# A change to a kernel

A Trainium2 kernel in Tile. Each change is traced through the code before it is run; then its result is given, and at the end why.

## The inputs

From the reference program:

~~~python
D_MODEL = 1024
BATCH = 1
SEQ = 256
DEPTH = 2
HEAD_DIM = 64
A_HEADS = 8
B_HEADS = 4
C_HEADS = 4
A_WIDTH = A_HEADS * HEAD_DIM
B_WIDTH = B_HEADS * HEAD_DIM
C_WIDTH = C_HEADS * HEAD_DIM
MIX_WIDTH = A_WIDTH + B_WIDTH + C_WIDTH
MOBA_BLOCK = 256
MOBA_TOPK = 3
MOBA_QCHUNK = 128
RET_CHUNK = 256
MLSTM_CHUNK = 128
PAD_MULT = 256
CONV_K = 4
RMS_EPS = 1e-6
HEAD_NORM_EPS = 1e-5
ROPE_BASE = 10000.0
SPLIT_SIZES = [A_WIDTH] * 4 + [B_WIDTH] * 4 + [C_WIDTH] * 5 + [C_HEADS, C_HEADS]
N_IN = sum(SPLIT_SIZES)
kernel_name = "hymba_style_moba_retention_mlstm_trunk"
_drawn_inputs = setup_inputs
def setup_inputs(seed: int = 0) -> dict:
    key = jax.random.key(seed)
    ks = jax.random.split(key, 12)
    f32 = jnp.float32
    x = jax.random.normal(ks[0], (BATCH, SEQ, D_MODEL), f32)
    norm_w = 1.0 + 0.02 * jax.random.normal(ks[1], (DEPTH, D_MODEL), f32)
    w_in = jax.random.normal(ks[2], (DEPTH, D_MODEL, N_IN), f32) * D_MODEL ** -0.5
    conv_w = jax.random.normal(ks[3], (DEPTH, CONV_K, 2 * C_WIDTH), f32) * CONV_K ** -0.5
    conv_b = 0.02 * jax.random.normal(ks[4], (DEPTH, 2 * C_WIDTH), f32)
    i_bias = 0.1 * jax.random.normal(ks[5], (DEPTH, C_HEADS), f32)
    f_bias = jnp.linspace(3.0, 6.0, C_HEADS, dtype=f32)[None, :] + 0.1 * jax.random.normal(ks[6], (DEPTH, C_HEADS), f32)
    gate_bias = jnp.concatenate([i_bias, f_bias], axis=-1)
    ret_norm_w = 1.0 + 0.02 * jax.random.normal(ks[7], (DEPTH, B_WIDTH), f32)
    mlstm_norm_w = 1.0 + 0.02 * jax.random.normal(ks[8], (DEPTH, C_WIDTH), f32)
    w_out = jax.random.normal(ks[9], (DEPTH, MIX_WIDTH, D_MODEL), f32) * MIX_WIDTH ** -0.5
    final_norm_w = 1.0 + 0.02 * jax.random.normal(ks[10], (D_MODEL,), f32)
    return {"x": x, "norm_w": norm_w, "w_in": w_in, "conv_w": conv_w, "conv_b": conv_b,
            "gate_bias": gate_bias, "ret_norm_w": ret_norm_w, "mlstm_norm_w": mlstm_norm_w,
            "w_out": w_out, "final_norm_w": final_norm_w}
def setup_inputs(seed=0):
    import zlib
    import numpy as np
    out = dict(_drawn_inputs(seed))
    spreads = {}
    factors = {'conv_b': 5.166, 'ret_norm_w': 5.813, 'mlstm_norm_w': 7.318, 'final_norm_w': 2.912}
    for name, (base, spread) in spreads.items():
        noise = np.random.default_rng([zlib.crc32(name.encode()), seed]).standard_normal(out[name].shape)
        drawn = base * np.exp(spread * noise) if base else spread * noise
        out[name] = __import__('jax').numpy.asarray(drawn.astype(out[name].dtype))
    for name, factor in factors.items():
        out[name] = (out[name] * factor).astype(out[name].dtype)
    return out
~~~

## The kernel

This version passes the check below. Parts that the changes do not touch are left out, as marked.

~~~python
import math
from contextlib import ExitStack
import numpy as np
import concourse.bass as bass
import concourse.tile as tile
from concourse import mybir
from concourse._compat import with_exitstack
F32 = mybir.dt.float32
F32R = mybir.dt.float32r
AF = mybir.ActivationFunctionType
OP = mybir.AluOpType
AX = mybir.AxisListType
S = 256
D_ = 1024
EPS = 1e-6
KT = 8
DEPTH = 2
HD = 64
AQ, AK, AV, AG = 0, 512, 1024, 1536
BQ, BK, BV, BG = 2048, 2304, 2560, 2816
CQ, CK, CV, CO, CG, CI = 3072, 3328, 3584, 3840, 4096, 4352
def _r(base, n):
    return np.arange(base, base + n)
def _wide(name, cols):
    return [(name + "_0", cols, 0, 4), (name + "_1", cols, 4, 8)]
CHUNKS = [
# ... lines 27 to 40 left out
OUT_ROWS = [768, 512, 0, 256]
W_SIZES = [(k1 - k0) * len(c) for _, c, k0, k1 in CHUNKS] + [2048] * 4
W_OFFS = np.concatenate([[0], np.cumsum(W_SIZES)]).tolist()
W_TOTAL = W_OFFS[-1]
P_NW, P_CW, P_CB, P_GB, P_YW = 0, 16, 48, 56, 72
P_N = 72 + 8
T_ID, T_DIST, T_COS, T_SIN, T_QS, T_MC, T_DEC = 0, 128, 512, 768, 1024, 1028, 1412
T_1 = 1028
T_N = 2948
# ... lines 50 to 60 left out
    e1 = np.arange(128, 256)[None, :] - 128 - p[:, None]
# ... lines 62 to 74 left out
    def __init__(self):
        self.time = None
        self.waiters = []
class Thread:
    def __init__(self, gen, prio, t, seq):
        self.gen, self.prio, self.t, self.seq = gen, prio, t, seq
        self.req = None
        self.src = None
        self.floor = 0.0
    def at(self, t):
        self.floor = max(self.floor, t)
class Sched:
    LAT = 230.0
    SELF = {"pe": 0.0, "dve": 130.0, "act": 130.0, "pool": 130.0, "sp": 0.0}
    def __init__(self):
        self.free = {"pe": 4300.0, "act": 2000.0, "dve": 1400.0, "pool": 3000.0, "sp": 1900.0}
        self.live = []
        self.pools = {}
        self.n = 0
        self.log = None
        self.cur = None
    def pool(self, tag, tiles):
        self.pools[tag] = [[(t, 0.0) for t in tiles], []]
    def spawn(self, gen, prio, t=0.0):
        if self.cur is not None:
            t = max(t, self.cur.t + (self.LAT if self.cur.src else 0.0), self.cur.floor)
        th = Thread(gen, prio, t, self.n)
        self.n += 1
        self.step(th, None)
        return th
    def step(self, th, val):
        was, self.cur = self.cur, th
        self._step(th, val)
        self.cur = was
    def _step(self, th, val):
        while True:
# ... lines 111 to 129 left out
            elif req[0] == "acq":
                have, queue = self.pools[req[1]]
                if not have:
                    queue.append(th)
                    return
                val, t = have.pop(0)
                th.at(t)
    def set(self, ev, t):
        ev.time = t
        ws, ev.waiters = ev.waiters, []
        for th in ws:
            th.at(t)
            self.step(th, th.t)
    def release(self, tag, tile_, t):
        have, queue = self.pools[tag]
        if queue:
            th = queue.pop(0)
            th.at(t)
            self.step(th, tile_)
        else:
            have.append((tile_, t))
    def run(self):
        while self.live:
            best = None
            for th in self.live:
                alt = None
                for way in th.req[1:]:
                    eng, cost, fn, after = way
                    if after is not None:
                        ready = after
                    elif th.src is None:
                        ready = th.t
                    else:
                        ready = th.t + (self.SELF[eng] if th.src == eng else self.LAT)
                    if after is None:
                        ready = max(ready, th.floor)
                    start = max(self.free.get(eng, 0.0), ready)
# ... lines 167 to 170 left out
                if best is None or key < best[0]:
                    best = (key, th, alt[2])
            (start, _, _), th, (eng, cost, fn, after) = best
            self.live.remove(th)
            ins = fn()
# ... lines 176 to 181 left out
def _n(ap):
    n = 1
    for s in ap.shape[1:]:
        n *= s
    return n
@with_exitstack
def trunk(ctx: ExitStack, tc: tile.TileContext, xp: bass.AP, w: bass.AP, fn: bass.AP,
          tab: bass.AP, out: bass.AP):
    nc = tc.nc
    cp = ctx.enter_context(tc.tile_pool(name="cp", bufs=1))
    pp = ctx.enter_context(tc.tile_pool(name="pp", bufs=1, space=bass.MemoryType.PSUM))
    ctx.enter_context(tc.manual_schedule())
    sc = Sched()
    def sb_tile(shape, name, dt=F32):
        return cp.tile(shape, dt, name=name)
    def sb_pool(tag, n, shape, dt=F32):
        sc.pool(tag, [sb_tile(shape, f"{tag}{i}", dt) for i in range(n)])
    def op(eng, cost, fn, after=None):
        return ("op", (eng, cost, fn, after))
    def isap(a):
        return isinstance(a, bass.AP)
    def V(name, out, *a, after=None, fast=False, **k):
        n = _n(a[0]) if name == "tensor_reduce" else _n(out)
        cost = n / (1.92 if fast else 0.96) + 69
        if name in ("tensor_scalar", "scalar_tensor_tensor"):
            cost += 61 * (isap(a[1]) + (isap(a[2]) if name == "tensor_scalar" else 0))
        if name == "tensor_tensor_reduce":
            cost = n / 1.3
        if name == "reciprocal":
            cost = 6.4 * n + 69
        return op("dve", cost, lambda: getattr(nc.vector, name)(out, *a, **k), after)
    def A(out, in_, func, after=None, table=False, **k):
        cost = _n(out) / 1.2 + 80 + 93 * sum(isap(v) for v in k.values())
        if func == AF.Ln or table:
            cost += 1283
        return op("act", cost, lambda: nc.scalar.activation(out, in_, func, **k), after)
    def CP(out, in_, fast=True):
        return A(out, in_, AF.Copy) + V("tensor_copy", out, in_, fast=fast)[1:]
    def G(cost, fn, after=None):
        return op("pool", cost, fn, after)
    def M(out, a, b, start, stop, after=None):
        n = _n(b)
        if a.dtype == F32R:
            cost = max(107.0, n / 2.4) + 3
        else:
            cost = 2 * max(107.0, n * 2 / 2.4 / 1.0) + 3
        return op("pe", cost, lambda: nc.tensor.matmul(out, a, b, start=start, stop=stop, skip_group_check=True),
                  after)
    def TR(out, in_, idn=None):
        idn = ident if idn is None else idn
        return op("pe", 110.0, lambda: nc.tensor.transpose(out, in_, idn))
    def D(cost, out, in_):
        return op("sp", cost, lambda: nc.sync.dma_start(out, in_))
    def wait(ev):
        return ("wait", ev)
    def prio(p):
        return ("prio", p)
    def acq(tag):
        return ("acq", tag)
    px = sb_tile([128, P_N + KT * S], "px")
    pr = px[:, :P_N]
    x = px[:, P_N:].rearrange("p (k t) -> p k t", t=S)
    tb = sb_tile([128, T_N], "tb")
    ident = tb[:, T_ID:T_ID + 128]
    ones = sb_tile([128, 2], "ones")
    ones4 = sb_tile([4, S], "ones4")
    mhalf = sb_tile([128, 16], "mhalf")
    va = sb_tile([128, 2, 8, 65], "va")
    vc = sb_tile([128, 2, 4, 65], "vc")
    vb = sb_tile([128, 2, 4, HD], "vb")
    cpad = sb_tile([128, 4, 3 + S], "cpad")
    xh = sb_tile([128, KT, S], "xh", F32R)
    xl = sb_tile([128, KT, S], "xl", F32R)
    yh = sb_tile([128, KT, S], "yh", F32R)
    yl = sb_tile([128, KT, S], "yl", F32R)
    sel = sb_tile([64, 4, 128], "sel", F32R)
    ub = sb_tile([64, 384], "ub", F32R)
    cu = sb_tile([4, 384], "cu")
    gi = sb_tile([4, 2, S], "gi")
    on_a = sb_tile([128, 2, 512], "on_a")
    on_b = sb_tile([128, 2, 256], "on_b")
    hc = sb_tile([128, 2, 256], "hc")
    rrow = sb_tile([128, S], "rrow")
    cr = sb_tile([128, S], "cr")
    sr = sb_tile([128, S], "sr")
    small = sb_tile([128, 448], "small")
    used = [0]
    def tiny(*shape):
        n = int(np.prod(shape))
        a = small[:, used[0]:used[0] + n]
        used[0] += n
        if len(shape) == 2:
            a = a.rearrange("p (a b) -> p a b", b=shape[1])
        elif len(shape) == 3:
            a = a.rearrange("p (a b c) -> p a b c", b=shape[1], c=shape[2])
        return a
    NW = len(W_SIZES)
    NL = DEPTH * NW
    sb_pool("raw", 3, [128, 2112])
    sb_pool("hi", 3, [128, 2112], F32R)
    sb_pool("lo", 3, [128, 2112], F32R)
    sb_pool("t512", 6, [128, 512])
    sb_pool("st", 9, [128, 512], F32R)
    sb_pool("sb", 4, [128, 384])
    sb_pool("et", 3, [128, 2, 384])
    sc.pool("pj", [pp.tile([128, 512], F32, name=f"pj{i}") for i in range(4)])
    sc.pool("mx", [pp.tile([128, 512], F32, name=f"mx{i}") for i in range(4)])
    nc.vector.memset(ones, 1.0)
    nc.scalar.activation(ones[:, 1:2], ones[:, 0:1], AF.Exp)
    nc.vector.memset(ones4, 1.0)
    nc.vector.memset(mhalf, -0.5)
    nc.gpsimd.memset(va, 1.0)
    nc.gpsimd.memset(vc, 1.0)
    nc.gpsimd.memset(cpad, 0.0)
    dummy = sc.pools["sb"][0][0][0]
    nc.vector.memset(dummy, 0.0)
    for _ in range(2):
        nc.tensor.matmul(sc.pools["mx"][0][3][0][:, :384], dummy[:, :128], dummy, start=True, stop=True)
    evs = {}
    def E(*key):
        if key not in evs:
            evs[key] = Event()
        return evs[key]
    raws, his, los = {}, {}, {}
    at_chunk = [0]
    b2 = lambda a: a.rearrange("p (a t) -> p a t", a=2)
    def loader():
        for i in range(NL):
            l, c = divmod(i, NW)
            n = W_SIZES[c]
            o = l * W_TOTAL + W_OFFS[c]
            if i == 1:
                continue
            t = yield acq("raw")
            raws[i] = t
            if i < 2:
                if i == 0:
                    t1 = yield acq("raw")
                    raws[1] = t1
                    for a, b in ((0, 1), (1, 2), (2, 4), (4, 6), (6, 8)):
                        o1, o2 = P_N + a * S if a else 0, P_N + b * S
                        e = yield D((o2 - o1) * 512 / 360.0, px[:, o1:o2], xp[:, o1:o2])
                        for k in range(a, b):
                            sc.set(E("x0", k), e + 1100)
                        for m in range(2):
                            e = yield D((b - a) * 364, (t, t1)[m][:, a * 256:b * 256],
                                        w[:, o + m * 2048 + a * 256:o + m * 2048 + b * 256])
                            for k in range(a, b):
                                sc.set(E("rawk", m, k), e + 1100)
                continue
            m = 2 if i == 2 else 1
            for j in range(m):
                a, b = j * n // m, (j + 1) * n // m
                e = yield D((b - a) * 512 / 360.0, t[:, a:b], w[:, o + a:o + b])
                for q in range(2 * j // m, 2 * (j + 1) // m):
                    sc.set(E("raw", i, q), e + 1100)
            if i == 2:
                e = yield D(1500, tb[:, :T_1], tab[:, :T_1])
                sc.set(E("tab"), e + 1100)
            if i == 4:
                e = yield D(3500, tb[:, T_1:], tab[:, T_1:])
                sc.set(E("tab2"), e + 1100)
        sc.spawn(last_in(), 2)
    def split_x(l, k):
        wk = pr[:, P_NW + l * 8 + k:P_NW + l * 8 + k + 1]
        yield A(xh[:, k, :], x[:, k, :], AF.Copy, scale=wk)
        t = yield V("scalar_tensor_tensor", xl[:, k, :], x[:, k, :], wk, xh[:, k, :].bitcast(F32),
                    op0=OP.mult, op1=OP.subtract)
        sc.set(E("x", l, k), t)
    def first_x(k):
        yield wait(E("x0", k))
        yield from split_x(0, k)
    def first_w(m, k):
        yield wait(E("rawk", m, k))
        a = slice(k * 256, (k + 1) * 256)
        yield A(his[m][:, a], raws[m][:, a], AF.Copy)
        t = yield V("tensor_tensor", los[m][:, a], raws[m][:, a], his[m][:, a].bitcast(F32), op=OP.subtract)
        sc.set(E("wk", m, k), t)
    def splitter():
# ... lines 361 to 367 left out
        for m in range(2):
            for k in range(KT):
                yield wait(E("wk", m, k))
            sc.release("raw", raws.pop(m), E("wk", m, KT - 1).time)
        for i in range(2, NL):
            n = W_SIZES[i % NW]
# ... lines 374 to 378 left out
            for j, (a, b) in enumerate(cut):
                yield wait(E("raw", i, j))
                t = yield A(h[:, a:b], raws[i][:, a:b], AF.Copy)
                ts_.append(t)
            for j, (a, b) in enumerate(cut):
                t = yield V("tensor_tensor", lo[:, a:b], raws[i][:, a:b], h[:, a:b].bitcast(F32),
                            op=OP.subtract, after=ts_[j])
                sc.set(E("w", i, j), t)
            sc.release("raw", raws.pop(i), t)
    def split_prio():
        return 0 if len(his) and max(his) <= at_chunk[0] + 1 else 6
    def norm(l):
        ss = None
        for k in range(0, KT, 2):
            for z in (k, k + 1):
                yield wait(E("x0", z) if l == 0 else E("res", l - 1, z))
            sq = yield acq("t512")
            yield A(sq, x[:, k:k + 2, :].rearrange("p a t -> p (a t)"), AF.Square)
            if ss is None:
                ss = sq
            else:
                e = yield V("tensor_tensor", ss, ss, sq, op=OP.add)
                sc.release("t512", sq, e)
        yield V("tensor_tensor", ss[:, :256], ss[:, :256], ss[:, 256:], op=OP.add)
        p = yield acq("mx")
        for b in range(2):
            e = yield M(p[:, b:b + 1], ss[:, b * 128:(b + 1) * 128], ones[:, 0:1], b == 0, True)
        sc.release("t512", ss, e)
        ms = tiny(2)
        yield V("tensor_scalar", ms, p[:, 0:2], 1.0 / D_, EPS, op0=OP.mult, op1=OP.add)
        rs = tiny(2)
        yield G(630, lambda: nc.gpsimd.tensor_tensor(rs, ms, mhalf[:, :2], op=OP.pow))
        yield wait(E("tab"))
        for b in range(2):
            yield TR(p[:, 128 + b * 128:256 + b * 128], rs[:, b:b + 1].to_broadcast([128, 128]))
        rh = tiny(2)
        yield V("tensor_scalar", rh, rs, 0.5, None, op0=OP.mult)
        e = yield A(rrow, p[:, 128:384], AF.Copy)
        sc.release("mx", p, e)
        norms[l] = (rs, rh)
        sc.set(E("rs", l), e)
        yield prio(2)
        yield V("tensor_tensor", cr, tb[:, T_COS:T_COS + S], rrow, op=OP.mult)
        e = yield V("tensor_tensor", sr, tb[:, T_SIN:T_SIN + S], rrow, op=OP.mult)
        sc.set(E("cs", l), e)
# ... lines 424 to 439 left out
    def last_add(b, j, c0, c1, p):
        yield wait(E("xt", b))
        xv = last["x"][:, b, c0:c1]
        yield V("tensor_tensor", xv, xv, p[:, :c1 - c0], op=OP.add)
        sq = yield acq("t512")
        e = yield A(sq[:, :c1 - c0], xv, AF.Square, accum_out=ssq[:, b, j:j + 1])
        sc.release("t512", sq, e)
        sc.set(E("ss", b, j), e)
        if (b, j) == (1, 1):
            yield wait(E("ss", b, 2))
        e = yield V("tensor_tensor", xv, xv, last["f"][:, c0:c1], op=OP.mult)
        sc.set(E("fx", b, j), e)
# ... lines 452 to 466 left out
    def last_out(b, c0, c1, rs):
        xv = last["x"][:, b, c0:c1]
        yield A(xv, xv, AF.Copy, scale=rs) + V("tensor_scalar", xv, xv, rs, None, op0=OP.mult, fast=True)[1:]
        yield D((c1 - c0) * 512 / 360.0, out[b * 128:(b + 1) * 128, c0:c1], xv)
    norms = {}
    def project():
        for l in range(DEPTH):
# ... lines 474 to 540 left out
            def outmm(i, ch, r, d):
# ... lines 542 to 544 left out
                o = p[:, n * 256:(n + 1) * 256]
                c_ = slice(d * 128, (d + 1) * 128)
                first = (i, r) == (ws_[0][0], 0)
                last = (i, r) == (ws_[3][0], 1)
                yield wait(E("w", i, r))
                yield wait(E("y", l, ch + r))
                yield M(o, h[:, r, c_], yh[:, ch + r, :], first and n == 0, False)
                yield M(o, h[:, r, c_], yl[:, ch + r, :], False, False)
                e = yield M(o, lo[:, r, c_], yh[:, ch + r, :], False, last)
                return e
            for part in (ws_[:2], ws_[2:]):
                at_chunk[0] = part[-1][0]
                if part[0] is ws_[2]:
                    sc.spawn(norm(l + 1), -1)
                for i, _ in part:
                    yield wait(E("w", i, 0))
                for ds_, tag in groups:
# ... lines 562 to 565 left out
                    for i, ch in part:
                        for r in range(2):
                            for d in ds_:
                                e = yield from outmm(i, ch, r, d)
                    if part[0] is ws_[2]:
                        sc.spawn(resid(l, ds_, acc[ds_[0]][0], tag), -1, e)
                for i, _ in part:
                    sc.release("hi", his.pop(i), e)
                    sc.release("lo", los.pop(i), e)
    def resid(l, ks, p, tag):
        a, b = ks[0], ks[-1] + 1
        e = yield V("tensor_tensor", x[:, a:b, :], x[:, a:b, :],
                    p[:, :(b - a) * 256].rearrange("p (a t) -> p a t", t=S), op=OP.add)
        sc.release(tag, p, e)
        for k in ks:
            sc.set(E("res", l, k), e)
        for k in ks:
            yield from split_x(l + 1, k)
    def out_last(base):
        l = DEPTH - 1
        ws_ = [(base + len(CHUNKS) + j, OUT_ROWS[j] // 128) for j in range(4)]
        acc = {}
        for part in (0, 1):
            pw = ws_[2 * part:2 * part + 2]
            at_chunk[0] = pw[-1][0]
            for b in range(2):
# ... lines 592 to 594 left out
                for j, (c0, c1) in enumerate(cuts):
# ... lines 596 to 598 left out
                    o = p[:, :c1 - c0]
                    bs = slice(b * 128, (b + 1) * 128)
                    for n, (i, ch) in enumerate(pw):
                        h = his[i][:, :2048].rearrange("p (r c) -> p r c", r=2)
                        lo = los[i][:, :2048].rearrange("p (r c) -> p r c", r=2)
                        for r in range(2):
                            yield wait(E("w", i, r))
                            yield wait(E("y", l, ch + r))
                            yield M(o, yh[:, ch + r, bs], h[:, r, c0:c1], part + n + r == 0, False)
                            yield M(o, yh[:, ch + r, bs], lo[:, r, c0:c1], False, False)
                            e = yield M(o, yl[:, ch + r, bs], h[:, r, c0:c1], False, part + n + r == 3)
                    if part:
                        sc.spawn(last_add(b, j, c0, c1, p), -1, e)
            for i, _ in pw:
                sc.release("hi", his.pop(i), e)
                sc.release("lo", los.pop(i), e)
    def row(a):
        return rrow.unsqueeze(1).to_broadcast([128, 2, S])
    def evac_aqk(l, name, p):
        yield wait(E("rs", l))
        t = yield acq("t512")
        if name[1] == "q":
            yield wait(E("tab"))
            for u in range(2):
                j = T_QS + 2 * int(name[2]) + u
                e = yield V("scalar_tensor_tensor", b2(t)[:, u], b2(p)[:, u], tb[:, j:j + 1], rrow, op0=OP.mult,
                            op1=OP.mult)
        else:
            e = yield V("tensor_tensor", b2(t), b2(p), row(0), op=OP.mult)
        sc.release("pj", p, e)
        yield prio(2)
        yield from (stack_w if name[1] == "q" else stack_m)(l, name, t)
        if name[1] == "k":
            g = int(name[2])
            yield wait(E("qk", l, f"aq{g}"))
            box = [0]
            for u in range(2):
                sc.spawn(pair_a(l, g, u, box), 2)
    bufs = {}
    up, dn_ = slice(0, 64), slice(64, 128)
    def stack_w(l, name, t):
        a = yield acq("st")
        b = yield acq("st")
        yield CP(a[up], t[up])
        e = yield CP(b[dn_], t[dn_])
        yield V("tensor_tensor", a[dn_], t[up], a[up].bitcast(F32), op=OP.subtract)
        e = yield V("tensor_tensor", b[up], t[dn_], b[dn_].bitcast(F32), op=OP.subtract)
        sc.release("t512", t, e)
        bufs[l, name] = (a, b)
        sc.set(E("qk", l, name), e)
    def stack_m(l, name, t):
        a = yield acq("st")
        b = yield acq("st")
        c = yield acq("st")
        e1 = yield CP(c, t)
        yield CP(a[up], t[up])
        yield CP(b[dn_], t[dn_])
        yield CP(a[dn_], t[up])
        e0 = yield CP(b[up], t[dn_])
        e = yield V("tensor_tensor", c, t, c.bitcast(F32), op=OP.subtract, after=e1)
        sc.release("t512", t, max(e, e0))
        bufs[l, name] = (a, b, c)
        sc.set(E("qk", l, name), max(e, e0))
    def drop(l, names, t):
        for n in names:
            for b in bufs.pop((l, n)):
                sc.release("st", b, t)
    def dots(p, w_, m_, u, hh, cuts, after=None):
        wv, mv, lv = b2(w_[hh]), b2(m_[hh]), b2(m_[2])
        half = (up, dn_)[hh]
        for o, ws_, ms in cuts:
            yield M(p[:, o], wv[:, u, ws_], mv[:, u, ms], True, False, after=after)
            yield M(p[:, o], wv[half, u, ws_], lv[half, u, ms], False, True, after=after)
    QK_CUTS = ((slice(0, 128), slice(0, 128), slice(0, 128)), (slice(128, 384), slice(128, 256), slice(0, 256)))
    KQ_CUTS = ((slice(0, 256), slice(0, 128), slice(0, 256)), (slice(256, 384), slice(128, 256), slice(128, 256)))
    def evac_av(l, name, ps):
        yield wait(E("rs", l))
        rs, rh = norms[l]
        for b in range(2):
            e = yield A(va[:, b, :, 0:HD], ps[b].rearrange("p (h e) -> p h e", e=HD), AF.Copy, scale=rs[:, b:b + 1])
            sc.release("pj", ps[b], e)
        sc.set(E("va", l), e)
    def pair_a(l, g, u, box):
        rs, rh = norms[l]
        et = yield acq("et")
        done = [Event(), Event()]
        for hh in range(2):
            sc.spawn(head_a(l, g, u, hh, et, done[hh]), 2)
        yield wait(done[0])
        yield wait(done[1])
        box[0] += 1
        if box[0] == 2:
            drop(l, (f"aq{g}", f"ak{g}"), done[1].time)
        yield wait(E("va", l))
        po = yield acq("mx")
        pv = po[:, :260].rearrange("p (b h e) -> p b h e", b=2, h=2)
        for hh in range(2):
            h = 4 * g + 2 * u + hh
            yield M(pv[:, 0, hh, :], et[:, hh, 0:128], va[:, 0, h, :], True, True)
            yield M(pv[:, 1, hh, :], et[:, hh, 128:256], va[:, 0, h, :], True, False)
            e = yield M(pv[:, 1, hh, :], et[:, hh, 256:384], va[:, 1, h, :], False, True)
        sc.release("et", et, e)
        rv = tiny(2, 2)
        yield V("reciprocal", rv, pv[:, :, :, HD])
        yield V("tensor_tensor", rv, rv, rh.unsqueeze(2).to_broadcast([128, 2, 2]), op=OP.mult)
        c0 = (4 * g + 2 * u) * HD
        e = yield V("tensor_tensor", on_a[:, :, c0:c0 + 128].rearrange("p b (h e) -> p b h e", e=HD),
                    pv[:, :, :, 0:HD], rv.unsqueeze(3).to_broadcast([128, 2, 2, HD]), op=OP.mult)
        sc.release("mx", po, e)
        sc.set(E("ona", l, 2 * g + u), e)
    def head_a(l, g, u, hh, et, done):
        h = 4 * g + 2 * u + hh
        s_ = yield acq("mx")
        yield from dots(s_, bufs[l, f"aq{g}"], bufs[l, f"ak{g}"], u, hh, QK_CUTS)
        sb = yield acq("sb")
        yield wait(E("tab"))
        m = tiny(2)
        f = 0.125 * 2.0 ** -(h + 1)
        for j, c in enumerate((slice(0, 128), slice(128, 384))):
            e = yield V("tensor_tensor_reduce", sb[:, c], s_[:, c], tb[:, T_DIST:T_DIST + 384][:, c], scale=1.0,
                        scalar=-3e38, op0=OP.add, op1=OP.max, accum_out=m[:, j:j + 1])
        sc.release("mx", s_, e)
        yield V("tensor_scalar", m, m, -f, None, op0=OP.mult)
        yield A(sb[:, 0:128], sb[:, 0:128], AF.Exp, scale=f, bias=m[:, 0:1])
        yield A(sb[:, 128:384], sb[:, 128:384], AF.Exp, scale=f, bias=m[:, 1:2])
        pt = yield acq("mx")
        for j in range(3):
            e = yield TR(pt[:, j * 128:(j + 1) * 128], sb[:, j * 128:(j + 1) * 128])
        sc.release("sb", sb, e)
        e = yield A(et[:, hh, :], pt[:, :384], AF.Copy)
        sc.release("mx", pt, e)
        sc.set(done, e)
    def evac_cqk(l, name, p):
        t = 0 if name == "cq" else 2
        yield wait(E("rs", l))
        if l:
            yield wait(E("conv", l - 1, name))
        e = yield V("tensor_tensor", cpad[:, t:t + 2, 3:], b2(p), row(0), op=OP.mult)
        sc.release("pj", p, e)
        yield prio(2)
        z = yield acq("t512")
        zv = b2(z)
        for u in range(2):
            o = P_CW + l * 16 + (t + u) * 4
            ob = P_CB + l * 4 + t + u
            yield A(zv[:, u], cpad[:, t + u, 3:], AF.Identity, scale=pr[:, o + 3:o + 4], bias=pr[:, ob:ob + 1])
            for j in (2, 1, 0):
                e = yield V("scalar_tensor_tensor", zv[:, u], cpad[:, t + u, j:j + S], pr[:, o + j:o + j + 1], zv[:, u],
                            op0=OP.mult, op1=OP.add)
        sc.set(E("conv", l, name), e)
        th = yield acq("t512")
        yield A(th, z, AF.Tanh, scale=0.5)
        e = yield V("scalar_tensor_tensor", th, th, 1.0, z, op0=OP.add, op1=OP.mult)
        sc.release("t512", z, e)
        yield from (stack_w if name == "ck" else stack_m)(l, name, th)
    def evac_cv(l, name, ps):
        yield wait(E("rs", l))
        rs, rh = norms[l]
        gt = tiny(2, 8)
        for b in range(2):
            e = yield V("scalar_tensor_tensor", gt[:, b], ps[b][:, 256:264], rs[:, b:b + 1],
                        pr[:, P_GB + l * 8:P_GB + l * 8 + 8], op0=OP.mult, op1=OP.add)
        for b in range(2):
            e2 = yield A(vc[:, b, :, 0:HD], ps[b][:, :256].rearrange("p (h e) -> p h e", e=HD), AF.Copy,
                         scale=rs[:, b:b + 1], after=e)
            sc.release("pj", ps[b], max(e, e2))
        yield prio(2)
        sc.set(E("vc", l), e2)
        f_ = gt[:, :, 4:8]
        ab, ge, gu, gl, gd, gr = [tiny(2, 4) for _ in range(6)]
        yield V("scalar_tensor_tensor", ab, f_, -1.0, f_, op0=OP.mult, op1=OP.max)
        yield A(ge, ab, AF.Exp, scale=-1.0)
        yield V("tensor_scalar", gu, ge, 1.0, None, op0=OP.add)
        yield A(gl, gu, AF.Ln)
        yield V("scalar_tensor_tensor", gd, gu, -1.0, ge, op0=OP.add, op1=OP.subtract)
        yield V("reciprocal", gr, gu)
        yield V("tensor_tensor", gd, gd, gr, op=OP.mult)
        yield V("tensor_tensor", gl, gl, gd, op=OP.subtract)
        yield V("scalar_tensor_tensor", f_, f_, 0.0, gl, op0=OP.min, op1=OP.subtract)
        pm = yield acq("mx")
        pg = b2(pm[:4, :])
        for a in range(2):
            for b in range(2):
                yield TR(pg[:, a, b * 128:(b + 1) * 128], gt[:, b, a * 4:a * 4 + 4])
        if l:
            yield wait(E("ubfree", l - 1))
        e = yield V("tensor_copy", gi, pg)
        sc.release("mx", pm, e)
        cb, ca = gi[:, 1], gi[:, 0]
        yield V("tensor_tensor_scan", cb, ones4, gi[:, 1], 0.0, op0=OP.mult, op1=OP.add)
        yield V("tensor_tensor", ca, gi[:, 0], cb, op=OP.subtract)
        yield V("tensor_tensor_scan", cu[:, :S], ca, ca, 0.0, op0=OP.max, op1=OP.max)
        yield V("tensor_copy", cu[:, S:], cu[:, 128:S], fast=True)
        yield V("tensor_copy", ub[0:4, :], cu, fast=True)
        e = yield V("tensor_tensor", ub[32:36, :], cu, ub[0:4, :].bitcast(F32), op=OP.subtract)
        sc.set(E("ub", l), e)
        yield V("tensor_tensor", cb, cb, cu[:, :S], op=OP.add)
        pm = yield acq("mx")
        pq = pm[:, :16].rearrange("p (a b h) -> p a b h", a=2, b=2)
        for a, src in ((0, ca), (1, cb)):
            for b in range(2):
                yield TR(pq[:, a, b], src[:, b * 128:(b + 1) * 128], ident[:4, :4])
        at = tiny(2, 2, 4)
        e = yield V("tensor_copy", at[:, 0], pq[:, 0])
        e2 = yield A(at[:, 1], pq[:, 1], AF.Exp, scale=-1.0, table=True)
        sc.release("mx", pm, max(e, e2))
        norms["at", l] = at
        yield wait(E("qk", l, "cq"))
        yield wait(E("qk", l, "ck"))
        box = [0]
        for u in range(2):
            sc.spawn(pair_c(l, u, box), 2, e2)
    def pair_c(l, u, box):
        at = norms["at", l]
        et = yield acq("et")
        done = [Event(), Event()]
        for hh in range(2):
            sc.spawn(head_c(l, u, hh, et, done[hh]), 2)
        yield wait(done[0])
        yield wait(done[1])
        box[0] += 1
        if box[0] == 2:
            drop(l, ("cq", "ck"), done[1].time)
            sc.set(E("ubfree", l), done[1].time)
        po = yield acq("mx")
        pv = po[:, :260].rearrange("p (b h e) -> p b h e", b=2, h=2)
        for hh in range(2):
            h = 2 * u + hh
            yield M(pv[:, 0, hh, :], et[:, hh, 0:128], vc[:, 0, h, :], True, True)
            yield M(pv[:, 1, hh, :], et[:, hh, 128:256], vc[:, 0, h, :], True, False)
            e = yield M(pv[:, 1, hh, :], et[:, hh, 256:384], vc[:, 1, h, :], False, True)
        sc.release("et", et, e)
        dn = tiny(2, 2)
# ... lines 832 to 836 left out
        e = yield V("tensor_tensor", hc[:, :, u * 128:(u + 1) * 128].rearrange("p b (h e) -> p b h e", e=HD),
                    pv[:, :, :, 0:HD], dn.unsqueeze(3).to_broadcast([128, 2, 2, HD]), op=OP.mult)
        sc.release("mx", po, e)
        sc.set(E("hc", l, u), e)
    def head_c(l, u, hh, et, done):
        h = 2 * u + hh
        at = norms["at", l]
        yield wait(E("sel"))
        pu = yield acq("mx")
        yield M(pu[:, :384], sel[:, h, :], ub, True, True)
        wt = yield acq("sb")
        e = yield V("tensor_tensor", wt, pu[:, :384], tb[:, T_MC:T_MC + 384], op=OP.add)
        sc.release("mx", pu, e)
        yield A(wt[:, 0:256], wt[:, 0:256], AF.Exp, scale=-1.0, bias=at[:, 0, 0, h:h + 1])
        e = yield A(wt[:, 256:384], wt[:, 256:384], AF.Exp, scale=-1.0, bias=at[:, 0, 1, h:h + 1])
        s_ = yield acq("mx")
        yield from dots(s_, bufs[l, "ck"], bufs[l, "cq"], u, hh, KQ_CUTS, e - 700)
        e = yield V("scalar_tensor_tensor", et[:, hh, :], s_[:, :384], 1.0 / 32.0, wt, op0=OP.mult, op1=OP.mult)
        sc.release("mx", s_, e)
        sc.release("sb", wt, e)
        sc.set(done, e)
    def evac_bqk(l, name, p):
# ... lines 859 to 861 left out
        for c in range(4):
            d = c ^ 1
            e0 = yield A(sw[d * 32:(d + 1) * 32, :], p[c * 32:(c + 1) * 32, :], AF.Copy)
        r_ = yield acq("t512")
        e = yield V("tensor_tensor", b2(r_), b2(p), cr.unsqueeze(1).to_broadcast([128, 2, S]), op=OP.mult)
        sc.release("pj", p, e)
        yield prio(2)
        yield V("tensor_tensor", b2(sw), b2(sw), sr.unsqueeze(1).to_broadcast([128, 2, S]), op=OP.mult)
        e = yield V("tensor_tensor", r_, r_, sw, op=OP.add)
        sc.release("t512", sw, e)
        yield from (stack_w if name == "bk" else stack_m)(l, name, r_)
# ... lines 873 to 875 left out
    def group_b(l):
# ... lines 877 to 883 left out
        for u in range(2):
            yield wait(done[u])
            et = bufs.pop((l, "eb", u))
            for hh in range(2):
                h = 2 * u + hh
                yield M(pv[:, 0, h, :], et[:, hh, 0:128], vb[:, 0, h, :], True, True)
                yield M(pv[:, 1, h, :], et[:, hh, 128:256], vb[:, 0, h, :], True, False)
                e = yield M(pv[:, 1, h, :], et[:, hh, 256:384], vb[:, 1, h, :], False, True)
            sc.release("et", et, e)
        drop(l, ("bq", "bk"), done[1].time)
        e = yield from head_norm(b2(pb), rh, on_b, pb)
        sc.set(E("onb", l), e)
    def pair_b(l, u, done):
        et = yield acq("et")
        for hh in range(2):
            h = 2 * u + hh
            s_ = yield acq("mx")
            yield from dots(s_, bufs[l, "bk"], bufs[l, "bq"], u, hh, KQ_CUTS)
            e = yield V("tensor_tensor", et[:, hh, :], s_[:, :384], tb[:, T_DEC + h * 384:T_DEC + (h + 1) * 384],
                        op=OP.mult)
            sc.release("mx", s_, e)
        bufs[l, "eb", u] = et
        sc.set(done, e)
    def evac_bv(l, name, ps):
        yield wait(E("rs", l))
        rs, rh = norms[l]
        for b in range(2):
            e = yield A(vb[:, b], ps[b][:, :256].rearrange("p (h e) -> p h e", e=HD), AF.Copy, scale=rs[:, b:b + 1])
        sc.set(E("vb", l), e)
        th = yield acq("t512")
        for b in range(2):
            e = yield A(th[:, b * 256:(b + 1) * 256], ps[b][:, 256:], AF.Tanh, scale=rh[:, b:b + 1])
            sc.release("pj", ps[b], e)
        yield prio(2)
        yield wait(E("hc", l, 0))
        yield wait(E("hc", l, 1))
        e = yield V("scalar_tensor_tensor", hc, b2(th), 1.0, hc, op0=OP.add, op1=OP.mult)
        sc.release("t512", th, e)
        e = yield from head_norm(hc, rh, hc, None)
        sc.set(E("onc", l), e)
    def head_norm(src, rh, on, bank):
        g = [128, 8, HD]
        hv = src.rearrange("p b (h e) -> p (b h) e", e=HD)
        ov = on.rearrange("p b (h e) -> p (b h) e", e=HD)
        st = tiny(8)
        yield V("tensor_reduce", st, hv, axis=AX.X, op=OP.add)
        yield V("tensor_scalar", st, st, 1.0 / HD, None, op0=OP.mult)
        e = yield V("tensor_tensor", ov, hv, st.unsqueeze(2).to_broadcast(g), op=OP.subtract)
        if bank is not None:
            sc.release("mx", bank, e)
# ... lines 934 to 936 left out
        vs = tiny(8)
        e = yield V("tensor_reduce", vs, sv, axis=AX.X, op=OP.add)
        sc.release("t512", sq, e)
        yield V("tensor_scalar", vs, vs, 1.0 / HD, 1e-5, op0=OP.mult, op1=OP.add)
        yield G(1600, lambda: nc.gpsimd.tensor_tensor(vs, vs, mhalf[:, :8], op=OP.pow))
        yield V("tensor_tensor", vs.rearrange("p (b h) -> p b h", b=2), vs.rearrange("p (b h) -> p b h", b=2),
                rh.unsqueeze(2).to_broadcast([128, 2, 4]), op=OP.mult)
        e = yield V("tensor_tensor", ov, ov, vs.unsqueeze(2).to_broadcast(g), op=OP.mult)
        return e
    def evac_gate(l, name, ps):
# ... lines 947 to 954 left out
        for b in range(2):
            th = yield acq("t512")
            y.append(th)
            yield A(th, ps[b], AF.Tanh, scale=rh[:, b:b + 1])
            e = yield V("scalar_tensor_tensor", th, th, 1.0, ps[b], op0=OP.add, op1=OP.mult)
            sc.release("pj", ps[b], e)
        yield prio(2)
        for ev in need:
            yield wait(ev)
        for j, (on, _) in enumerate(halves):
            js = slice(j * 256, (j + 1) * 256)
            for b in range(2):
                e = yield V("tensor_tensor", y[b][:, js], y[b][:, js], on[:, b, :], op=OP.mult)
            sc.spawn(y_out(l, y, j, halves[j][1], done := Event()), 1, e)
            if j == 0:
                first = done
        yield wait(first)
        yield wait(done)
        for t in y:
            sc.release("t512", t, max(first.time, done.time))
    def y_out(l, y, j, ch, done):
        q = yield acq("mx")
        for t in range(2):
            for b in range(2):
                e = yield TR(q[:, t * 256 + b * 128:t * 256 + (b + 1) * 128],
                             y[b][:, j * 256 + t * 128:j * 256 + (t + 1) * 128])
        sc.set(done, e)
        for t in range(2):
            qt = q[:, t * 256:(t + 1) * 256]
            if ch < 4:
                yield A(yh[:, ch + t, :], qt, AF.Copy)
                e = yield V("tensor_tensor", yl[:, ch + t, :], qt, yh[:, ch + t, :].bitcast(F32), op=OP.subtract)
            else:
                wt = pr[:, P_YW + l * 4 + ch - 4 + t:P_YW + l * 4 + ch - 3 + t]
                yield A(yh[:, ch + t, :], qt, AF.Copy, scale=wt)
                e = yield V("scalar_tensor_tensor", yl[:, ch + t, :], qt, wt, yh[:, ch + t, :].bitcast(F32),
                            op0=OP.mult, op1=OP.subtract)
            sc.set(E("y", l, ch + t), e)
        sc.release("mx", q, e)
    EVAC = {"aq": evac_aqk, "ak": evac_aqk, "av": evac_av, "cq": evac_cqk, "ck": evac_cqk, "cv": evac_cv,
            "bq": evac_bqk, "bk": evac_bqk, "bv": evac_bv, "cg": evac_gate, "ag": evac_gate}
    def consts():
        yield wait(E("tab2"))
        g = [64, 4, 128]
        yield V("tensor_tensor", sel, ident[:64, 0:4].unsqueeze(2).to_broadcast(g),
                ident[:64, 32:36].unsqueeze(2).to_broadcast(g), op=OP.add)
        e = yield A(ub, tb[:64, T_MC:T_MC + 384], AF.Copy, scale=0.0)
        sc.set(E("sel"), e)
    sc.spawn(loader(), 0)
    sc.spawn(norm(0), -1)
    sc.spawn(splitter(), split_prio)
    sc.spawn(consts(), 2)
    sc.spawn(project(), 5)
    sc.run()
def kernel(x, norm_w, w_in, conv_w, conv_b, gate_bias, ret_norm_w, mlstm_norm_w, w_out, final_norm_w):
    import concourse.bacc as _bacc
    import concourse.tile as _tile
    from concourse.bass_utils import run_bass_kernel_spmd as _run
    f = lambda a: np.asarray(a, dtype=np.float32)
    x, w_in, w_out = f(x), f(w_in), f(w_out)
    xT = x[0].T.reshape(KT, 128, S).transpose(1, 0, 2).reshape(128, KT * S)
    w = np.empty((128, DEPTH * W_TOTAL), np.float32)
    par = np.zeros((128, P_N), np.float32)
    for l in range(DEPTH):
        for c, (_, cols, k0, k1) in enumerate(CHUNKS):
            o = l * W_TOTAL + W_OFFS[c]
            w[:, o:o + W_SIZES[c]] = w_in[l][k0 * 128:k1 * 128, cols].reshape(k1 - k0, 128, -1).transpose(1, 0, 2).reshape(128, -1)
        for j, r in enumerate(OUT_ROWS):
            o = l * W_TOTAL + W_OFFS[len(CHUNKS) + j]
            w[:, o:o + 2048] = w_out[l][r:r + 256].reshape(2, 128, D_).transpose(1, 0, 2).reshape(128, -1)
        par[:, P_NW + 8 * l:P_NW + 8 * l + 8] = f(norm_w)[l].reshape(8, 128).T
        par[:, P_CW + 16 * l:P_CW + 16 * l + 16] = (
            f(conv_w)[l].reshape(4, 4, 128).transpose(2, 1, 0).reshape(128, 16))
        par[:, P_CB + 4 * l:P_CB + 4 * l + 4] = f(conv_b)[l].reshape(4, 128).T
        par[:, P_GB + 8 * l:P_GB + 8 * l + 8] = f(gate_bias)[l][None, :]
        par[:, P_YW + 4 * l:P_YW + 4 * l + 2] = f(ret_norm_w)[l].reshape(2, 128).T
        par[:, P_YW + 4 * l + 2:P_YW + 4 * l + 4] = f(mlstm_norm_w)[l].reshape(2, 128).T
    fn = np.ascontiguousarray(np.broadcast_to(f(final_norm_w), (128, D_)))
    ins = {"xp": np.concatenate([par, xT], 1), "w": w, "fn": fn, "tab": _tables()}
    nc = _bacc.Bacc("TRN2", target_bir_lowering=False, num_devices=1)
    args = [nc.dram_tensor(n, a.shape, mybir.dt.from_np(a.dtype), kind="ExternalInput").ap() for n, a in ins.items()]
    args.append(nc.dram_tensor("out", (S, D_), F32, kind="ExternalOutput").ap())
    with _tile.TileContext(nc) as tc:
# ... lines 1038 to 1041 left out
~~~

## The check

Each version is built for the chip and then run in the instruction-level simulator with its race detector on. The run must end, and the outputs must be finite and agree with the reference within bounds. A version can fail by a data race, a semaphore race, a deadlock, NaN or inf, wrong values, a read of memory that it has not written, or a refusal by the build. The simulator fills memory that was never written with NaN and refuses most reads of bytes that still belong to an earlier tile. Tile gives a tile its slot at its first write; tiles of one tag take their slots in the order in which the code first writes them, while other ready work may be reordered; a deadlock over slots is found when the kernel is built.

## Change 1, to the kernel above

~~~diff
--- before.py
+++ after.py
@@ -244,7 +244,6 @@
     tb = sb_tile([128, T_N], "tb")
     ident = tb[:, T_ID:T_ID + 128]
     ones = sb_tile([128, 2], "ones")
-    ones4 = sb_tile([4, S], "ones4")
     mhalf = sb_tile([128, 16], "mhalf")
     va = sb_tile([128, 2, 8, 65], "va")
     vc = sb_tile([128, 2, 4, 65], "vc")
@@ -254,8 +253,8 @@
     xl = sb_tile([128, KT, S], "xl", F32R)
     yh = sb_tile([128, KT, S], "yh", F32R)
     yl = sb_tile([128, KT, S], "yl", F32R)
-    sel = sb_tile([64, 4, 128], "sel", F32R)
-    ub = sb_tile([64, 384], "ub", F32R)
+    sel = sb_tile([128, 4, 128], "sel", F32R)
+    ub = sb_tile([128, 384], "ub", F32R)
     cu = sb_tile([4, 384], "cu")
     gi = sb_tile([4, 2, S], "gi")
     on_a = sb_tile([128, 2, 512], "on_a")
@@ -281,18 +280,22 @@
     sb_pool("hi", 3, [128, 2112], F32R)
     sb_pool("lo", 3, [128, 2112], F32R)
     sb_pool("t512", 6, [128, 512])
-    sb_pool("st", 9, [128, 512], F32R)
+    sb_pool("st", 7, [128, 512], F32R)
+    sb_pool("zu", 2, [128, 512], F32R)
+    sb_pool("zd", 2, [128, 512], F32R)
     sb_pool("sb", 4, [128, 384])
     sb_pool("et", 3, [128, 2, 384])
     sc.pool("pj", [pp.tile([128, 512], F32, name=f"pj{i}") for i in range(4)])
     sc.pool("mx", [pp.tile([128, 512], F32, name=f"mx{i}") for i in range(4)])
     nc.vector.memset(ones, 1.0)
     nc.scalar.activation(ones[:, 1:2], ones[:, 0:1], AF.Exp)
-    nc.vector.memset(ones4, 1.0)
     nc.vector.memset(mhalf, -0.5)
     nc.gpsimd.memset(va, 1.0)
     nc.gpsimd.memset(vc, 1.0)
     nc.gpsimd.memset(cpad, 0.0)
+    for tag, half in (("zu", slice(64, 128)), ("zd", slice(0, 64))):
+        for t, _ in sc.pools[tag][0]:
+            nc.gpsimd.memset(t[half].bitcast(F32), 0.0)
     dummy = sc.pools["sb"][0][0][0]
     nc.vector.memset(dummy, 0.0)
     for _ in range(2):
@@ -649,26 +652,26 @@
     def stack_m(l, name, t):
         a = yield acq("st")
         b = yield acq("st")
-        c = yield acq("st")
-        e1 = yield CP(c, t)
-        yield CP(a[up], t[up])
-        yield CP(b[dn_], t[dn_])
+        c = yield acq("zu")
+        d = yield acq("zd")
+        e1 = yield CP(a[up], t[up])
+        e2 = yield CP(b[dn_], t[dn_])
         yield CP(a[dn_], t[up])
         e0 = yield CP(b[up], t[dn_])
-        e = yield V("tensor_tensor", c, t, c.bitcast(F32), op=OP.subtract, after=e1)
+        yield V("tensor_tensor", c[up], t[up], a[up].bitcast(F32), op=OP.subtract, after=e1)
+        e = yield V("tensor_tensor", d[dn_], t[dn_], b[dn_].bitcast(F32), op=OP.subtract, after=e2)
         sc.release("t512", t, max(e, e0))
-        bufs[l, name] = (a, b, c)
+        bufs[l, name] = (a, b, c, d)
         sc.set(E("qk", l, name), max(e, e0))
     def drop(l, names, t):
         for n in names:
-            for b in bufs.pop((l, n)):
-                sc.release("st", b, t)
+            for tag, b in zip(("st", "st", "zu", "zd"), bufs.pop((l, n))):
+                sc.release(tag, b, t)
     def dots(p, w_, m_, u, hh, cuts, after=None):
-        wv, mv, lv = b2(w_[hh]), b2(m_[hh]), b2(m_[2])
-        half = (up, dn_)[hh]
+        wv, mv, lv = b2(w_[hh]), b2(m_[hh]), b2(m_[2 + hh])
         for o, ws_, ms in cuts:
             yield M(p[:, o], wv[:, u, ws_], mv[:, u, ms], True, False, after=after)
-            yield M(p[:, o], wv[half, u, ws_], lv[half, u, ms], False, True, after=after)
+            yield M(p[:, o], wv[:, u, ws_], lv[:, u, ms], False, True, after=after)
     QK_CUTS = ((slice(0, 128), slice(0, 128), slice(0, 128)), (slice(128, 384), slice(128, 256), slice(0, 256)))
     KQ_CUTS = ((slice(0, 256), slice(0, 128), slice(0, 256)), (slice(256, 384), slice(128, 256), slice(128, 256)))
     def evac_av(l, name, ps):
@@ -785,7 +788,7 @@
         e = yield V("tensor_copy", gi, pg)
         sc.release("mx", pm, e)
         cb, ca = gi[:, 1], gi[:, 0]
-        yield V("tensor_tensor_scan", cb, ones4, gi[:, 1], 0.0, op0=OP.mult, op1=OP.add)
+        yield V("tensor_tensor_scan", cb, ones[0:4, 0:1].to_broadcast([4, S]), gi[:, 1], 0.0, op0=OP.mult, op1=OP.add)
         yield V("tensor_tensor", ca, gi[:, 0], cb, op=OP.subtract)
         yield V("tensor_tensor_scan", cu[:, :S], ca, ca, 0.0, op0=OP.max, op1=OP.max)
         yield V("tensor_copy", cu[:, S:], cu[:, 128:S], fast=True)
@@ -995,10 +998,10 @@
             "bq": evac_bqk, "bk": evac_bqk, "bv": evac_bv, "cg": evac_gate, "ag": evac_gate}
     def consts():
         yield wait(E("tab2"))
-        g = [64, 4, 128]
-        yield V("tensor_tensor", sel, ident[:64, 0:4].unsqueeze(2).to_broadcast(g),
-                ident[:64, 32:36].unsqueeze(2).to_broadcast(g), op=OP.add)
-        e = yield A(ub, tb[:64, T_MC:T_MC + 384], AF.Copy, scale=0.0)
+        g = [128, 4, 128]
+        yield V("tensor_tensor", sel, ident[:, 0:4].unsqueeze(2).to_broadcast(g),
+                ident[:, 32:36].unsqueeze(2).to_broadcast(g), op=OP.add)
+        e = yield A(ub, tb[:, T_MC:T_MC + 384], AF.Copy, scale=0.0)
         sc.set(E("sel"), e)
     sc.spawn(loader(), 0)
     sc.spawn(norm(0), -1)
~~~

### Trace

1. Hunks in order.
   - `ones4` ([4,256]) is dropped, with its memset and its one reader.
   - `sel` and `ub` grow from 64 to 128 partitions.
   - Pool `st` goes from 9 to 7 tiles. New pools `zu` and `zd` hold 2 tiles each of [128,512] F32R.
   - GpSimd memsets write 0 to rows 64-127 of the `zu` tiles and rows 0-63 of the `zd` tiles, through `bitcast(F32)`.
   - `stack_m` takes a, b, c (`zu`) and d (`zd`), and makes two half subtractions.
   - `drop` zips tags. `dots` uses `m_[2 + hh]` over all 128 rows.
   - The scan reads `ones[0:4, 0:1].to_broadcast([4, S])`.
   - `consts` fills 128 rows of `sel` and `ub`.

2. Space: does it still fit?
   - Bytes per partition: px 8512, tb 11792, ones 8, mhalf 64, va 4160, vc 2080, vb 2048, cpad 4144; running sum 32808.
   - xh, xl, yh, yl add 32768: 65576. sel 2048, ub 1536, cu 1536, gi 2048: 72744. on_a 4096, on_b 2048, hc 2048: 80936. rrow, cr, sr 3072 and small 1792: 85800.
   - raw, hi, lo are nine tiles of 8448, or 76032: 161832. t512 12288: 174120. st 14336, zu 4096, zd 4096: 196648. sb 6144, et 9216: 212008.
   - Padding to 32 bytes adds 24 for `ones`, 16 for `cpad` and 16 for `tb`: 212064.
   - The Trainium skill's SBUF page gives about 208 KiB usable on trn2, which is 212992. That leaves 928 bytes; with `ones4` kept it would be 213088, over the limit. The listed tiles fit. `last_in` and `last_norm` are partly left out, so tiles made there are not visible.

3. Who reads `ones4` now?
   - The only printed reader was the scan. Its replacement reads column 0 of `ones`.
   - `nc.vector.memset(ones, 1.0)` writes both columns, and the activation overwrites only `ones[:, 1:2]` with e. Column 0 stays 1.0.
   - The scan is cb = 1*cb + f, as before. The step-0 source starts at partition 0, as `gi` does. `rs[:, b:b + 1].to_broadcast([128, 128])` already uses this form. Closed.

4. `stack_m` arithmetic, hh=0 then hh=1.
   - `CP(a[up], t[up])` precedes `c[up] = t[up] - a[up]`, so c holds the low part in rows 0-63 and the memset zeros in 64-127.
   - `d[dn_] = t[dn_] - b[dn_]` puts the low part in rows 64-127, with zeros in 0-63.
   - `stack_w` gives a[up]=hi, a[dn_]=lo for the even head, and b[dn_]=hi, b[up]=lo for the odd head.
   - hh=0: the first matmul gives hi*mhi + lo*mhi. The second, over 128 rows, gives hi*mlo + lo*0.
   - hh=1: `m_[3]` is d, so b[dn_]*d[dn_] is hi*mlo and b[up]*0 is 0. Both equal the old half-row product. All rows of a and b are written, so no NaN multiplies a zero.
   - Each subtraction's operands share a start quadrant: rows 0 for `up`, rows 64 for `dn_`.

5. Do the zeros survive reuse of a `zu` tile? Printed code writes only `c[up]` and `d[dn_]`. `drop` maps the four-tuple to st, st, zu, zd and the two-tuple to st, st, so a zd tile never enters the zu pool. The zeros hold through both layers.

6. Indexing in `dots`: the calls are (aq, ak), (ck, cq) and (bk, bq). The second of each goes through `stack_m` (ak, cq, bq), so index 2 + hh always exists.

7. Can 7 `st` tiles starve?
   - A pair now needs 4 instead of 5. First pair: q takes 2, k takes 2, 3 remain. The next first stack takes 2, its partner takes 1 and queues.
   - When the first pair drops, 4 return. The partner gets its second tile; later threads get the rest in queue order. At a middle trip the holdings are 2+2+2+1 with one pair complete, which then drops.
   - `zu` and `zd` are taken after both `st` tiles, 2 of each. A third m-stack waiting on `zu` waits for a pair that is already complete.
   - Three unmatched first stacks (6 held) before any partner would stall. The chunk order is left out in lines 27 to 40, so this is excluded only if partners follow closely. The old code had the same shape: after a pair of 5, the remaining 4 took one stack and part of its partner.

8. `sel` and `ub` at 128 rows.
   - `ident[:, 0:4] + ident[:, 32:36]` is nonzero only at rows 0-3 and 32-35; rows 64-127 are zero.
   - `A(ub, tb[:, T_MC:...], scale=0.0)` reads 128 rows of `tb`, loaded whole by the second table DMA (T_MC = T_1 = 1028), and `consts` waits on `tab2`. The result is zero if the mask is finite; `_tables` is partly left out, so rows 64-127 cannot be checked there.
   - `ub[0:4]` and `ub[32:36]` are written as before. The matmul's operands both have 128 partitions. Rows 64-127 add 0.
   - The cost estimates use `shape[1:]`, so they are unchanged.

9. Are the GpSimd memsets legal, and ordered?
   - They write SBUF, from partitions 64 and 0, as fp32, at aligned addresses. GpSimd's bar on PSUM does not touch these SBUF writes.
   - Matmul reads of c and d depend on them through the same tile; Tile adds those waits. The DVE writes are to the other rows.
   - Remaining question: a builder check that F32R matmul operands come from an F32R write. The memset writes as F32, while the passing code zeroes `ub` with an F32R activation. The Trainium skill does not state such a check. Zero is unaffected by rounding, so the values are right either way; the builder's acceptance is not shown.

10. PSUM: each cut still has one start=True and one start=False matmul on the same columns. Contraction over 128 rows instead of 64 changes no output partition or column.

11. Weighing: no certain fault appears. The remaining risks are a refusal of the F32-typed memset of an F32R tile, a starved `st` pool under an unseen chunk order, and the 928-byte space margin. The riskiest new access is the full-row read of c and d, closed by `nc.gpsimd.memset(t[half].bitcast(F32), 0.0)` together with the half-row subtractions. The version is expected to pass.

Verdict before the run: it passes the check (chance of passing: 73 in 100).

### Result

The version passed the check. It also gave the right result on a Trainium2 chip.

## Why change 1 passed

A near version was refused by the build:

~~~text
ValueError: Not enough space for pool "cp" with 208.09375 kb per partition, max_allocated=0 in MemoryType.SB. There was 207.8740234375 kb per partition left
  Pool allocated at kernel.py:191
  line 1043, in kernel: trunk(tc, *args)
~~~

From that version to this one:

~~~diff
--- before.py
+++ after.py
@@ -245,5 +245,4 @@
     ident = tb[:, T_ID:T_ID + 128]
     ones = sb_tile([128, 2], "ones")
-    ones4 = sb_tile([4, S], "ones4")
     mhalf = sb_tile([128, 16], "mhalf")
     va = sb_tile([128, 2, 8, 65], "va")
@@ -291,5 +290,4 @@
     nc.vector.memset(ones, 1.0)
     nc.scalar.activation(ones[:, 1:2], ones[:, 0:1], AF.Exp)
-    nc.vector.memset(ones4, 1.0)
     nc.vector.memset(mhalf, -0.5)
     nc.gpsimd.memset(va, 1.0)
@@ -791,5 +789,5 @@
         sc.release("mx", pm, e)
         cb, ca = gi[:, 1], gi[:, 0]
-        yield V("tensor_tensor_scan", cb, ones4, gi[:, 1], 0.0, op0=OP.mult, op1=OP.add)
+        yield V("tensor_tensor_scan", cb, ones[0:4, 0:1].to_broadcast([4, S]), gi[:, 1], 0.0, op0=OP.mult, op1=OP.add)
         yield V("tensor_tensor", ca, gi[:, 0], cb, op=OP.subtract)
         yield V("tensor_tensor_scan", cu[:, :S], ca, ca, 0.0, op0=OP.max, op1=OP.max)
~~~

The narrowest place is SBUF space. The change turns 9 `st` tiles into 7 and adds 2 `zu` and 2 `zd`, each 2048 bytes per partition, so the pool grows by two tiles, 4096 bytes. Dropping `ones4 = sb_tile([4, S], "ones4")` returns 1024 bytes, because the pool counts a 4-row tile in every partition.

With `ones4` kept, the printed tiles padded to 32 bytes sum to 213088 bytes, which is exactly the message's 208.09375 kb. The message leaves 207.8740234375 kb, or 212863 bytes: 225 too few. Without it the sum is 212064, with 799 bytes free. The message gives the rule: "Not enough space for pool "cp"".

The line that makes the removal sound is `ones[0:4, 0:1].to_broadcast([4, S])`. Column 0 keeps the 1.0 of `nc.vector.memset(ones, 1.0)`, since the activation writes only `ones[:, 1:2]`. The scan therefore still computes the running sum.

The full-row product in `dots` holds because `nc.gpsimd.memset(t[half].bitcast(F32), 0.0)` fills the half of each `zu` and `zd` tile that `stack_m` never writes, and `drop` returns each tile to its own tag.

The trace in hindsight. The forecast was right. Step 2 decided it, with steps 3 and 4 for the values. Its sums of 212064 and 213088 recount; the second equals the message.

False in step 2: "which is 212992. That leaves 928 bytes". The message allows 212863, leaving 799; the skill's figure is approximate. Step 11 repeats "the 928-byte space margin".

Step 7's "waits for a pair that is already complete" is false except in the middle of a `drop`: a third m-stack at `zu` holds 2 `st` tiles and the other two m-stacks hold 4, so only 1 of 7 is left and neither other pair can hold its 4. Such a wait would be a stall, which only the left-out chunk order excludes.

The result settles the open doubts: no further `cp` tile hides in left-out lines (the total matches exactly), the builder accepts the F32 memset of F32R tiles, the smaller `st` pool does not stall here, and the unseen mask rows in step 8 do no harm. The chip run agrees.

To carry over. When a change adds full-height tiles to a nearly full SBUF pool, add up, for every tag, `bufs` times its largest tile in padded bytes per partition (with `bufs=1` and a name for each tile, as here, that is every tile), charging tiles of few rows in full, against the limit the builder reports. When a constant tile is replaced by a broadcast, check that its source column still holds that constant.
